# Two-layer transformer block: attention with gMLP, S5 mixer, routed experts

A Trainium2 kernel in Tile, and a series of changes to it. Each change is traced through the code, then its result is given.

The kernel keeps six token tiles of 1024 features in `self.X` and adds to them in place: `mixer0` with `attention`, then `moe`, then `mixer1`, which updates tiles `NCT` to `NT - 1`. Before an expert layer `ffn_in` scales each tile by its reciprocal RMS, applies the modulation, stores the rows to `fD` in DRAM and forms router logits in `lg`. `route` and `slot_table` turn the logits into per-expert gather and scatter indices, and `moe` runs each of 32 experts on 64 gathered rows, with further blocks under `tc.If` where an expert has more. Weight chunks rotate through four `wpool` and three `wx` slots, and `wload` makes each load after the first two depend on the load two before it. The build derives waits between engines from tile accesses, and a pool slot is given to a new tile only after every access to the old one.

## The inputs

The reference program's inputs, by name, type and shape:

~~~text
x: float32 [1, 512, 1024]
c: float32 [1, 1024]
ctx: float32 [1, 256, 1024]
c_ctx: float32 [1024]
w_mod: float32 [2, 1024, 6144]
b_mod: float32 [2, 6144]
norm_mix_g: float32 [2, 1024]
norm_ffn_g: float32 [2, 1024]
mix_w_in: float32 [1, 1024, 1792]
mix_w_out: float32 [1, 1024, 1024]
q_norm_g: float32 [1, 64]
k_norm_g: float32 [1, 64]
gmlp_norm_g: float32 [1, 512]
gmlp_w_spatial: float32 [1, 8, 128, 128]
gmlp_b_spatial: float32 [1, 8, 128]
s5_w_in: float32 [1, 1024, 512]
s5_a_re: float32 [1, 2, 32, 64]
s5_a_im: float32 [1, 2, 32, 64]
s5_log_dt: float32 [1, 2, 32]
s5_b_re: float32 [1, 2, 32, 64, 16]
s5_b_im: float32 [1, 2, 32, 64, 16]
s5_c_re: float32 [1, 2, 32, 16, 64]
s5_c_im: float32 [1, 2, 32, 16, 64]
s5_d: float32 [1, 512]
s5_w_glu: float32 [1, 512, 512]
s5_b_glu: float32 [1, 512]
s5_w_out: float32 [1, 512, 1024]
moe_w_group: float32 [2, 1024, 4]
moe_b_group: float32 [2, 4]
moe_w_router: float32 [2, 1024, 32]
moe_b_router: float32 [2, 32]
moe_w1: float32 [2, 32, 1024, 512]
moe_w3: float32 [2, 32, 1024, 512]
moe_w2: float32 [2, 32, 512, 1024]
final_norm_g: float32 [1024]
~~~

## The kernel

This version passes the check below. Parts that the changes do not touch are left out, as marked.

~~~python
from contextlib import ExitStack
import numpy as np
import concourse.bass as bass
import concourse.tile as tile
from concourse import mybir
from concourse._compat import with_exitstack
F32 = mybir.dt.float32
I32 = mybir.dt.int32
BF16 = mybir.dt.bfloat16
F32R = mybir.dt.float32r
AF = mybir.ActivationFunctionType
OP = mybir.AluOpType
AX = mybir.AxisListType
PSUM = bass.MemoryType.PSUM
DRAM = bass.MemoryType.DRAM
D = 1024
KD = 8
SEQ = 512
CTX = 256
NT = 6
NCT = 2
EPS = 1e-6
NW = 4
NX = 3
NX0 = 1
AHEAD = 2
GA = 3
def _constants():
# ... lines 29 to 32 left out
    c["slot"] = np.tile((r % 64).astype(np.float32)[None], (128, 1))
# ... lines 34 to 36 left out
    col = np.tile(np.arange(64), SEQ // 64).astype(np.float32)
# ... lines 38 to 54 left out
    c["g2"] = np.tile(np.array([4.0 - i for i in range(4)], np.float32)[None], (128, 1))
    c["e2"] = np.tile(np.array([8.0 - i for i in range(8)], np.float32)[None], (128, 1))
# ... lines 57 to 70 left out
_CONSTS, _COFF = _constants()
class Kernel:
    def __init__(self, tc, ctx, args):
# ... lines 74 to 76 left out
        self.wpool = ctx.enter_context(tc.tile_pool(name="wpool", bufs=NW))
        self.const = ctx.enter_context(tc.tile_pool(name="const", bufs=1))
        self.sm = ctx.enter_context(tc.tile_pool(name="sm", bufs=2))
        self.psA = ctx.enter_context(tc.tile_pool(name="psA", bufs=4, space=PSUM))
        self.psB = ctx.enter_context(tc.tile_pool(name="psB", bufs=2, space=PSUM))
        self.dram = ctx.enter_context(tc.tile_pool(name="dram", bufs=1, space=DRAM))
        self.evac_n = 0
        self.loads = []
    def pa(self, shape, name="pa"):
        t = self.psA.tile([128, 512], F32, name=name, tag="A")
        n = 1
        for s in shape[1:]:
            n *= s
        v = t[:shape[0], :n]
        if len(shape) == 3:
            v = v.rearrange("p (a b) -> p a b", a=shape[1])
        if len(shape) == 4:
            v = v.rearrange("p (a b c) -> p a b c", a=shape[1], b=shape[2])
        return v
    def pb(self, name="pb"):
        return self.psB.tile([128, 2, 512], F32, name=name, tag="B")
    def wload(self, src, shape, name="W", pool=None):
        w = (pool or self.wpool).tile([128, 4096], F32, name=name, tag="W")
        n = 1
        for s in shape:
            n *= s
        v = w[:, :n].rearrange("p (a b) -> p a b", a=shape[0])
        d = self.nc.sync.dma_start(v, src)
        if len(self.loads) >= AHEAD:
            self.tc.add_manual_dep(d.ins, self.loads[-AHEAD].ins.name,
                                   mybir.DependencyInfo(mybir.DependencyClass.Sync, mybir.DependencyReason.DATA),
                                   reason="loads in flight")
        self.loads.append(d)
        return v
    def evac(self, out, in_):
        self.evac_n += 1
        if self.evac_n % 2:
            self.nc.vector.tensor_copy(out, in_)
        else:
            self.nc.scalar.copy(out, in_)
    def split(self, hi, lo, x, eng=None):
        self.nc.scalar.copy(hi, x)
        (eng or self.nc.vector).tensor_sub(lo, x, hi)
    def wsplit(self, w, c0):
        t = self.wpool.tile([128, 2, KD, 256], F32R, name="Whl", tag="W")
# ... lines 122 to 125 left out
    def matmul3(self, p, a, b, start, stop):
        for i, (x, y) in enumerate(((0, 0), (0, 1), (1, 0))):
            self.nc.tensor.matmul(p, a[x], b[y], start=start and i == 0, stop=stop and i == 2)
    def rsqrt(self, ss, n, scale, name="rs"):
        nc, sm = self.nc, self.sm
        v = sm.tile([128, n], F32, name=name + "v", tag="rsv", bufs=1)
        nc.vector.tensor_scalar(v, ss, scale, EPS, op0=OP.mult, op1=OP.add)
        i = sm.tile([128, n], I32, name=name + "i", tag="rsi", bufs=1)
        nc.vector.tensor_single_scalar(i, v.bitcast(I32), 1, op=OP.arith_shift_right)
        j = sm.tile([128, n], I32, name=name + "j", tag="rsj", bufs=1)
        nc.vector.tensor_scalar(j, i, -1.0, 1597463007.0, op0=OP.mult, op1=OP.add)
        y = sm.tile([128, n], F32, name=name + "y", tag="rsy", bufs=2)
        t = sm.tile([128, n], F32, name=name + "t", tag="rst", bufs=1)
        src = j.bitcast(F32)
        for _ in range(3):
            nc.vector.tensor_mul(t, src, src)
            nc.vector.scalar_tensor_tensor(t, t, -0.5, v, op0=OP.mult, op1=OP.mult)
            nc.vector.scalar_tensor_tensor(y, t, 1.5, src, op0=OP.add, op1=OP.mult)
            src = y
        return y
    def rows_T(self, rows, nrows, n, name):
        nc = self.nc
        a = self.sm.tile([nrows * n, 128], F32, name=name + "r", tag="rowsT", bufs=1)
# ... lines 149 to 151 left out
        t = self.const.tile([128, nrows * n], F32, name=name)
        nc.vector.tensor_copy(t, p)
        return t
    def bcast(self, col, name="pbc"):
        p = self.pb(name)
        for kf in range(KD):
            self.nc.tensor.transpose(p[:, kf // 4, (kf % 4) * 128:(kf % 4 + 1) * 128],
                                     col[:, kf:kf + 1].to_broadcast([128, 128]), self.ident)
        return p
    def setup(self):
        nc, const = self.nc, self.const
        cc = self.sm.tile([16, 128], F32, name="cc", bufs=1)
        nc.sync.dma_start(cc[0:8], self.in_c.rearrange("o (k p) -> (o k) p", p=128))
        nc.sync.dma_start(cc[8:16], self.in_c_ctx.rearrange("(k p) -> k p", p=128))
        cp = const.tile([128, _CONSTS["cpack"].shape[1]], F32, name="cpack")
# ... lines 167 to 169 left out
        self.X = const.tile([128, NT, D], F32, name="X")
# ... lines 171 to 174 left out
        rows = self.sm.tile([96, 128], F32, name="bmr", tag="rowsT", bufs=1)
        nc.scalar.dma_start(rows, self.in_b_mod.rearrange("l (a p) -> (l a) p", p=128))
        grows = self.sm.tile([32, 128], F32, name="gr", bufs=1)
# ... lines 178 to 180 left out
        p = self.pa([128, 16])
        nc.tensor.transpose(p, cc, self.ident[:16, :16])
        self.sc = const.tile([128, KD, 32], F32, name="sc")
        nc.vector.memset(self.sc, 0.0)
        nc.vector.tensor_copy(self.sc[:, :, 0:2], p.rearrange("p (c k) -> p k c", c=2))
        p = self.pa([128, 128])
        nc.tensor.transpose(p[:, 0:96], rows, self.ident[:96, :96])
        nc.tensor.transpose(p[:, 96:128], grows, self.ident[:32, :32])
        bg = const.tile([128, 128], F32, name="bmT")
        nc.vector.tensor_copy(bg, p)
# ... lines 191 to 193 left out
        self.ss = const.tile([128, NT], F32, name="ssq")
        self.M = [const.tile([128, 6, KD, 2], F32, name=f"M{l}") for l in range(2)]
        nc.scalar.dma_start(cp[:, 128:], self.cpack[:, 128:])
        self.tri16 = const.tile([128, 128], BF16, name="tri16")
        nc.gpsimd.tensor_copy(self.tri16, self.c["tri"])
        self.ones16 = const.tile([128, 128], BF16, name="ones16")
        nc.gpsimd.memset(self.ones16, 1.0)
    def const_pack(self, pool, pack):
        t = pool.tile([128, _CONSTS[pack].shape[1]], F32, name=pack)
# ... lines 203 to 207 left out
    def adaln_piece(self, l, i, w):
# ... lines 209 to 214 left out
        s = self.sm.tile([128, 512], F32, name="adp", tag="adp")
        nc.scalar.copy(s, p)
        q = self.pa([128, 4, 4, 32])
        for b in range(4):
            nc.tensor.transpose(q[:, b].rearrange("p j c -> p (j c)"), s[:, b * 128:(b + 1) * 128], self.ident)
        v, h = divmod(i, 2)
        r = self.sm.tile([128, 4, 2], F32, name="adr", tag="adr")
        nc.vector.tensor_reduce(r, q[:, :, :, 0:2].rearrange("p b j c -> p b c j"), axis=AX.X, op=OP.add)
        ks = slice(4 * h, 4 * h + 4)
        nc.vector.tensor_add(self.M[l][:, v, ks], r, self.bm[:, l, v, ks][:, :, None].to_broadcast([128, 4, 2]))
    def stats(self, tiles):
        nc = self.nc
        n = len(tiles)
        ss = self.sm.tile([128, n], F32, name="ss")
        for i, t in enumerate(tiles):
            junk = self.pb("junk")
            nc.scalar.activation(junk.rearrange("p a n -> p (a n)"), self.X[:, t], AF.Square,
                                 accum_out=ss[:, i:i + 1])
        return self.rsqrt(ss, n, 1.0 / D)
    def square(self, t, pool):
        junk = pool.tile([128, D], BF16, name="junk", tag="junk", bufs=1)
        self.nc.scalar.activation(junk, self.X[:, t], AF.Square, accum_out=self.ss[:, t:t + 1])
    def scale1(self, l, v, g, name):
        t = self.const.tile([128, KD, 2], F32, name=name)
        self.nc.vector.scalar_tensor_tensor(t, self.M[l][:, v], 1.0, g[:, :, None].to_broadcast([128, KD, 2]),
                                            op0=OP.add, op1=OP.mult)
        return t
    def modulated_T(self, l, hT, rs, pool):
        nc = self.nc
        A = self.scale1(l, 1, self.gmix[l], f"Amix{l}")
        for cond, tiles in ((1, range(NCT)), (0, range(NCT, NT))):
            xh = []
            for t in tiles:
                h = pool.tile([128, D], F32, name="xh", tag="xh")
                eng = nc.vector if t % 2 else nc.gpsimd
                eng.tensor_scalar(h, self.X[:, t], rs[:, t:t + 1], None, op0=OP.mult)
                xh.append(h)
            n = len(xh) * 128
# ... lines 253 to 264 left out
    def start(self, hT, pool):
        nc = self.nc
        A = self.const.tile([128, KD, 2], F32, name="Amix0")
        S = self.M[0][:, 0]
        xh = [None] * NT
        for tiles in (range(NCT, NT), range(NCT)):
            rs = self.stats(tiles)
            for i, t in enumerate(tiles):
                xh[t] = pool.tile([128, D], F32, name="xh", tag="xh", bufs=NT)
                nc.vector.tensor_scalar(xh[t], self.X[:, t], rs[:, i:i + 1], None, op0=OP.mult)
        for half in range(2):
# ... lines 276 to 280 left out
            for kf in range(4 * half, 4 * half + 4):
                h = pool.tile([128, NT * 128], F32, name="ht", tag="ht", bufs=3)
# ... lines 283 to 295 left out
    def brow(self, pool, src, n, name):
        t = pool.tile([128, n], F32, name=name)
        self.nc.gpsimd.dma_start(t, bass.AP(tensor=src.tensor, offset=src.offset, ap=[[0, 128], [1, n]]))
        return t
    def rope_tables(self, pool, g, scale, name):
# ... lines 301 to 304 left out
        cg = pool.tile([128, 4, 64], F32, name=name + "c")
        sg = pool.tile([128, 4, 64], F32, name=name + "s")
# ... lines 307 to 315 left out
    def qk_norm(self, raw, H, tabs, pool, name):
        nc = self.nc
        gb, cg, sg = tabs
        ss = self.sm.tile([128, NT * H], F32, name=name + "ss", bufs=1)
        for t in range(NT):
            sq = pool.tile([128, H, 64], F32, name="sq", tag="sq", bufs=2)
# ... lines 322 to 324 left out
        def turn(t):
# ... lines 326 to 331 left out
            b = pool.tile([128, H, 64], F32, name="rb", tag="rb", bufs=1)
# ... lines 333 to 345 left out
    def mixer0(self):
# ... lines 347 to 349 left out
        with ExitStack() as outer:
            with tc.tile_pool(name="hTp", bufs=1, side="right") as hp_, ExitStack() as es:
                hT = hp_.tile([128, 2, KD, NT * 128], F32R, name="hT")
                with tc.tile_pool(name="xhp", bufs=1, side="right") as xp:
                    self.start(hT, xp)
                pool = outer.enter_context(tc.tile_pool(name="mx", bufs=1))
                V = pool.tile([128, NT, 128], F32, name="V")
                gT = pool.tile([128, 4, NT * 128], F32, name="gT")
                qraw = pool.tile([128, NT, 8, 64], F32, name="qraw")
                kraw = pool.tile([128, NT, 2, 64], F32, name="kraw")
                p2 = es.enter_context(tc.tile_pool(name="mx2", bufs=1, side="right"))
                lng = self.brow(p2, self.in_gmlp_norm_g[0], 512, "lng")
                bsp = p2.tile([128, 4, 128], F32, name="bsp")
# ... lines 363 to 368 left out
                wsp = p2.tile([128, 8, 128], F32, name="wsp")
# ... lines 370 to 372 left out
                W = self.wload(wi[:, :, 512:768], (KD, 256))
# ... lines 374 to 399 left out
                def gate(t):
                    vg = vgs[t] = p2.tile([128, 512], F32, name="vg", tag="vg", bufs=3)
# ... lines 402 to 405 left out
                    st = self.sm.tile([128, 6], F32, name="bst")
                    nc.vector.bn_stats(st, vg)
                    mv = self.sm.tile([128, 2], F32, name="mv")
# ... lines 409 to 435 left out
                def upart(i, j, between=None):
                    us = []
                    fs = slice(j * 128, (j + 1) * 128)
                    for n in range(2):
# ... lines 440 to 444 left out
                        u = pool.tile([128, 384], F32, name="u", tag="u", bufs=2)
# ... lines 446 to 453 left out
                pu = es.enter_context(tc.tile_pool(name="mx4", bufs=1, side="right"))
                kp = outer.enter_context(tc.tile_pool(name="mk", bufs=1))
                kT = kp.tile([128, 2, 2, NT * 128], F32R, name="kT")
                for t in range(NT):
                    k2 = pu.tile([128, 2, 2, 2, 64], F32R, name="k2", tag="k2", bufs=2)
# ... lines 459 to 471 left out
    def attention(self, qraw, kT, V, gT, wo, WO0):
        nc, tc = self.nc, self.tc
        with tc.tile_pool(name="wx0", bufs=NX0, side="right") as wx, \
                tc.tile_pool(name="mx3", bufs=1, side="right") as p3:
            WO1 = self.wload(wo[:, :, 512:1024], (KD, 512), pool=wx)
            WO = []
# ... lines 478 to 486 left out
            def keys(t):
                return NCT if t < NCT else NT
            def queries(t):
                q2 = p3.tile([128, 8, 2, 64], F32R, name="q2", tag="q2", bufs=1)
                self.split(q2[:, :, 0], q2[:, :, 1], qraw[:, t])
                qT = p3.tile([128, 8, 128], F32R, name="qT", tag="qT", bufs=2)
                for g in range(2):
                    p = self.pa([128, 4, 128], name="pq")
                    for i in range(4):
                        nc.tensor.transpose(p[:, i], q2[:, 4 * g + i].rearrange("p a d -> p (a d)").bitcast(F32),
                                            self.ident)
                    self.evac(qT[:, 4 * g:4 * g + 4], p)
                st[t] = dict(qT=qT, rsum=self.sm.tile([128, 8], F32, name="rsum"), P={}, PT={})
            def scores(t, h):
                o = st[t]
                na, nn = (2, 384) if keys(t) == NT else (1, 256)
                S = self.pb("S")
                for i in range(na):
                    for x in range(2):
                        nc.tensor.matmul(S[:, i, :nn], o["qT"][:, h], kT[:, h // 4, x, i * nn:(i + 1) * nn],
                                         start=(x == 0), stop=(x == 1))
                sv = S[:, 0:na, :nn]
                nm = self.sm.tile([128, 1], F32, name="nm", bufs=3)
                nc.vector.tensor_reduce(nm, sv, axis=AX.XY, op=OP.max, negate=True)
                P = p3.tile([128, NT * 128], F32, name="P", tag="P", bufs=2)
                nc.scalar.activation(P[:, :na * nn].rearrange("p (a n) -> p a n", a=na), sv, AF.Exp,
                                     bias=nm, accum_out=o["rsum"][:, h:h + 1])
                o["P"][h] = P
            def turn(t, h):
                o = st[t]
                PT = p3.tile([128, NT, 128], F32, name="PT", tag="PT", bufs=3)
# ... lines 518 to 534 left out
            def concat(t):
                o = st[t]
                rinv = self.sm.tile([128, 8], F32, name="rinv")
                nc.vector.reciprocal(rinv, o["rsum"])
                rb = p3.tile([128, 8, 64], F32, name="rb3", tag="rb3")
# ... lines 540 to 543 left out
                r = p3.tile([128, 4, 128], F32, name="rT", tag="rT")
                nc.scalar.copy(r, p)
                nc.vector.tensor_mul(r, o["ops"], r)
                cat = o["cat"] = p3.tile([128, 2, KD, 128], F32R, name="cat", tag="cat", bufs=1)
# ... lines 548 to 550 left out
            def out(t, n):
                cat = st[t]["cat"]
                cond = 1 if t < NCT else 0
                if cond not in Gs:
                    Gs[cond] = self.bvec(p3, 0, 2, cond, "gate")
                G = Gs[cond]
                p = self.pa([128, 512], name="py")
# ... lines 558 to 562 left out
                y = self.sm.tile([128, 512], F32, name="yg", tag="adp")
                nc.vector.tensor_mul(y, p, G[:, n * 512:(n + 1) * 512])
                xs = self.X[:, t, n * 512:(n + 1) * 512]
                nc.gpsimd.tensor_add(xs, xs, y)
                if n:
                    self.square(t, p3)
# ... lines 569 to 601 left out
    def bvec(self, pool, l, v, cond, name, bufs=1):
        p = self.bcast(self.M[l][:, v, :, cond])
        t = pool.tile([128, D], F32, name=name, tag=name, bufs=bufs)
        self.evac(t.rearrange("p (a n) -> p a n", a=2), p)
        return t
    def ffn_in(self, l, tiles, pool, fD, lg):
        nc = self.nc
        nt = len(tiles)
        t0 = tiles[0]
        wr = pool.tile([128, KD, 36], F32, name="wr")
        nc.scalar.dma_start(wr[:, :, 0:4], self.in_moe_w_group[l].rearrange("(k p) n -> p k n", p=128))
        nc.scalar.dma_start(wr[:, :, 4:36], self.in_moe_w_router[l].rearrange("(k p) n -> p k n", p=128))
        br = pool.tile([128, 36], F32, name="br")
        for src, a, n in ((self.in_moe_b_group[l], 0, 4), (self.in_moe_b_router[l], 4, 32)):
            nc.scalar.dma_start(br[:, a:a + n], bass.AP(tensor=src.tensor, offset=src.offset, ap=[[0, 128], [1, n]]))
        A = self.scale1(l, 4, self.gffn[l], f"Affn{l}")
        S = self.M[l][:, 3]
        rs = self.rsqrt(self.ss, NT, 1.0 / D)
        fT = pool.tile([128, KD, nt * 128], F32, name="fT")
        groups = [(0, NCT, NT - NCT)] + ([(1, 0, NCT)] if t0 == 0 else [])
        for cond, at, n in groups:
            xh = []
            for t in range(at, at + n):
                h = pool.tile([128, D], F32, name="fxh", tag="fxh", bufs=4)
                nc.vector.tensor_scalar(h, self.X[:, t], rs[:, t:t + 1], None, op0=OP.mult)
                xh.append(h)
            cs = slice((at - t0) * 128, (at - t0 + n) * 128)
            for kf in range(KD):
                p = self.pa([128, n * 128], name="pf")
                for i in range(n):
                    nc.tensor.transpose(p[:, i * 128:(i + 1) * 128], xh[i][:, kf * 128:(kf + 1) * 128], self.ident)
                a, b = A[:, kf, cond:cond + 1], S[:, kf, cond:cond + 1]
                if kf % 2:
                    nc.vector.tensor_scalar(fT[:, kf, cs], p, a, b, op0=OP.mult, op1=OP.add)
                else:
                    nc.scalar.activation(fT[:, kf, cs], p, AF.Identity, bias=b, scale=a)
            for i in range(at - t0, at - t0 + n):
                q = self.pa([128, 36], name="pl")
                for k in range(KD):
                    nc.tensor.matmul(q, fT[:, k, i * 128:(i + 1) * 128], wr[:, k], start=(k == 0), stop=(k == KD - 1))
                nc.vector.tensor_add(lg[:, i], q, br)
        def rows(i):
            p = self.pb("pfr")
            f = pool.tile([128, D], F32, name="f", tag="f", bufs=2)
            for k in range(KD):
                nc.tensor.transpose(p[:, k // 4, (k % 4) * 128:(k % 4 + 1) * 128], fT[:, k, i * 128:(i + 1) * 128],
                                    self.ident)
            nc.scalar.copy(f.rearrange("p (a n) -> p a n", a=2), p)
            nc.scalar.dma_start(fD[i * 256:(i + 1) * 256].rearrange("(p h) n -> p (h n)", h=2), f)
        for i in range(nt):
            rows(i)
    def first_max(self, pool, v, n, pref, name):
        nc = self.nc
        nt = v.shape[1]
        m = pool.tile([128, nt], F32, name=name + "m")
        nc.vector.tensor_reduce(m, v, axis=AX.X, op=OP.max)
        e = pool.tile([128, nt, n], F32, name=name + "e")
        nc.vector.tensor_tensor(e, v, m[:, :, None].to_broadcast([128, nt, n]), op=OP.is_equal)
        nc.vector.tensor_mul(e, e, pref[:, None, :].to_broadcast([128, nt, n]))
        q = pool.tile([128, nt], F32, name=name + "q")
        nc.vector.tensor_reduce(q, e, axis=AX.X, op=OP.max)
        nc.vector.tensor_tensor(e, e, q[:, :, None].to_broadcast([128, nt, n]), op=OP.is_equal)
        return m, e
    def route(self, lg, nt, pool, keep):
        nc = self.nc
        T = nt * 128
        gl = lg[:, :, 0:4]
        el = lg[:, :, 4:36].rearrange("p t (g e) -> p t g e", g=4)
        gm, gh = self.first_max(pool, gl, 4, self.c["g2"], "rg")
        gd = pool.tile([128, nt, 4], F32, name="gd")
        nc.vector.tensor_sub(gd, gl, gm[:, :, None].to_broadcast([128, nt, 4]))
        tmp = pool.tile([128, nt, 4, 8], F32, name="rtmp")
        nc.vector.tensor_mul(tmp, el, gh[:, :, :, None].to_broadcast([128, nt, 4, 8]))
        sel = pool.tile([128, nt, 8], F32, name="sel")
        nc.vector.tensor_reduce(sel, tmp.rearrange("p t g e -> p t e g"), axis=AX.X, op=OP.add)
        m1, h1 = self.first_max(pool, sel, 8, self.c["e2"], "r1")
        nc.vector.scalar_tensor_tensor(sel, h1, -3.0e38, sel, op0=OP.mult, op1=OP.add)
        m2, h2 = self.first_max(pool, sel, 8, self.c["e2"], "r2")
        dm = pool.tile([128, nt], F32, name="dm")
        nc.vector.tensor_sub(dm, m2, m1)
        nc.scalar.activation(gd, gd, AF.Exp)
        nc.scalar.activation(dm, dm, AF.Exp)
        oh = pool.tile([128, 2, nt, 32], F32, name="oh")
        for k, h in enumerate((h1, h2)):
            nc.vector.tensor_mul(oh[:, k].rearrange("p t (g e) -> p t g e", g=4),
                                 gh[:, :, :, None].to_broadcast([128, nt, 4, 8]),
                                 h[:, :, None, :].to_broadcast([128, nt, 4, 8]))
        ohs = pool.tile([128, nt, 32], BF16, name="ohs")
        nc.vector.tensor_add(ohs, oh[:, 0], oh[:, 1])
        p1 = self.pa([128, nt, 32])
        nc.tensor.matmul(p1, self.tri16, ohs, start=True, stop=True)
        p2 = self.pa([128, nt, 32])
        nc.tensor.matmul(p2, self.ones16, ohs, start=True, stop=True)
        cum = pool.tile([128, nt + 1, 32], F32, name="cum")
        nc.vector.memset(cum[:, 0], 0.0)
        for t in range(nt):
            nc.vector.tensor_add(cum[:, t + 1], cum[:, t], p2[:, t])
        cnt = keep.tile([128, 32], I32, name="cnt")
        nc.vector.tensor_copy(cnt, cum[:, nt])
        rank = pool.tile([128, nt, 32], F32, name="rank")
        nc.vector.tensor_add(rank, p1, cum[:, :nt])
        rk = keep.tile([128, 2, nt], F32, name="rk")
        for k in range(2):
            rt = pool.tile([128, nt, 32], F32, name="rt")
            nc.vector.tensor_mul(rt, rank, oh[:, k])
            nc.vector.tensor_reduce(rk[:, k], rt, axis=AX.X, op=OP.add)
        wk = pool.tile([128, 2, nt], F32, name="wk")
        gs = pool.tile([128, nt], F32, name="gs")
        nc.vector.tensor_reduce(gs, gd, axis=AX.X, op=OP.add)
        g2 = pool.tile([128, nt], F32, name="gs2")
        nc.vector.scalar_tensor_tensor(g2, dm, 1.0, gs, op0=OP.add, op1=OP.mult)
        nc.vector.reciprocal(wk[:, 0], g2)
        nc.vector.tensor_mul(wk[:, 1], wk[:, 0], dm)
        R = keep.tile([128, 2, nt, 32, 2], F32, name="R")
        tokc = self.c["tok"]
        for k in range(2):
            tk = pool.tile([128, nt], F32, name="tk")
            nc.vector.tensor_scalar(tk, tokc[:, :nt], float(k * T), None, op0=OP.add)
            nc.vector.tensor_mul(R[:, k, :, :, 0], oh[:, k], tk[:, :, None].to_broadcast([128, nt, 32]))
            nc.gpsimd.tensor_mul(R[:, k, :, :, 1], oh[:, k], wk[:, k][:, :, None].to_broadcast([128, nt, 32]))
        return cnt, rk, R
    def slot_table(self, pool, rk, R, nt, base, experts, name):
        nc = self.nc
        T = nt * 128
        e0, ne = experts
        p = self.pa([128, 2 * ne], name="ptab")
        for k in range(2):
            r = pool.tile([128, nt], F32, name=name + "r", tag="tbr", bufs=2)
            if isinstance(base, float):
                nc.vector.tensor_scalar(r, rk[:, k], base, None, op0=OP.subtract)
            else:
                nc.vector.tensor_scalar(r, rk[:, k], base, None, op0=OP.subtract)
            a = pool.tile([128, nt, 128], F32, name=name + "a", tag="tba", bufs=2)
            nc.vector.tensor_tensor(a, self.c["slot"][:, None, :].to_broadcast([128, nt, 128]),
                                    r[:, :, None].to_broadcast([128, nt, 128]), op=OP.is_equal)
            for t in range(nt):
                nc.tensor.matmul(p, a[:, t], R[:, k, t, e0:e0 + ne].rearrange("p e c -> p (e c)"),
                                 start=(k == 0 and t == 0), stop=(k == 1 and t == nt - 1))
        tab = pool.tile([128, ne, 2], F32, name=name + "t", tag=name + "t")
        nc.vector.tensor_copy(tab.rearrange("p e c -> p (e c)"), p)
        v = tab[:, :, 0]
        em = pool.tile([128, ne], F32, name=name + "em", tag="tbem")
        nc.vector.tensor_scalar(em, v, 0.0, self.c["far"], op0=OP.is_equal, op1=OP.mult)
        k2 = pool.tile([128, ne], F32, name=name + "k2", tag="tbk2")
        nc.vector.tensor_scalar(k2, v, float(T), 2.0 * T, op0=OP.is_gt, op1=OP.mult)
        z = pool.tile([128, ne], F32, name=name + "z", tag="tbz")
        nc.vector.tensor_scalar(z, v, 1.0, 2.0, op0=OP.subtract, op1=OP.mult)
        nc.vector.scalar_tensor_tensor(z, z, self.c["half"], em, op0=OP.add, op1=OP.add)
        si = pool.tile([128, ne], I32, name=name + "s", tag=name + "s")
        nc.vector.tensor_copy(si, z)
        gi = pool.tile([128, ne], I32, name=name + "g", tag=name + "g")
        nc.vector.tensor_sub(gi, z, k2)
        return gi, si, tab[:, :, 1]
    def gather(self, pool, gi, T, fD):
        xg = self.xgs[self.xgn % len(self.xgs)]
        self.xgn += 1
# ... lines 758 to 761 left out
    def gathered_T(self, pool, xg, tag="xT", bufs=2):
        nc = self.nc
        p = self.pa([128, 4, 128], name="pxT")
        for j in range(4):
            nc.tensor.transpose(p[:, j], xg[:, j * 128:(j + 1) * 128], self.ident)
        xT = pool.tile([128, 4, 128], F32, name="xT", tag=tag, bufs=bufs)
        nc.scalar.copy(xT, p)
        return xT
    def expert_block(self, pool, W, xT, si, wt, T, yD, between=None):
        nc = self.nc
        W1, W3, W2 = W
        ph = [self.pa([128, 256], name=f"ph{w}") for w in range(2)]
        for w, Wx in enumerate((W1, W3)):
            for k in range(KD):
                lhs = xT[:, k % 4, (k // 4) * 64:(k // 4) * 64 + 64]
                for n in range(2):
                    nc.tensor.matmul(ph[w][64 * n:64 * n + 64], lhs, Wx[:, k, n * 256:(n + 1) * 256],
                                     start=(k == 0), stop=(k == KD - 1), tile_position=(0, 64 * n))
        h = pool.tile([128, 256], F32, name="h", tag="h", bufs=2)
        nc.scalar.activation(h, ph[0], AF.Silu)
        for q in range(2):
            qs = slice(q * 128, (q + 1) * 128)
            nc.vector.tensor_mul(h[:, qs], h[:, qs], ph[1][:, qs])
        if between is not None:
            between()
        hT = []
        for q in range(2):
            p = self.pa([128, 128], name="phT")
            nc.tensor.transpose(p, h[:, q * 128:(q + 1) * 128], self.ident)
            t = pool.tile([128, 128], F32, name="hT", tag="hT", bufs=4)
            nc.vector.tensor_copy(t, p)
            hT.append(t)
        py = self.pa([128, 512], name="py")
        for i, k in enumerate((0, 2, 1, 3)):
            lhs = hT[k % 2][:, (k // 2) * 64:(k // 2) * 64 + 64]
            for n in range(2):
                nc.tensor.matmul(py[64 * n:64 * n + 64], lhs, W2[:, k, n * 512:(n + 1) * 512],
                                 start=(i == 0), stop=(i == 3), tile_position=(0, 64 * n))
        y = pool.tile([128, 512], F32, name="y", tag="y", bufs=4)
        nc.vector.tensor_scalar(y, py, wt, None, op0=OP.mult)
        nc.gpsimd.indirect_dma_start(out=yD, out_offset=bass.IndirectOffsetOnAxis(ap=si, axis=0), in_=y,
                                     in_offset=None, bounds_check=4 * T - 1, oob_is_err=False)
    def moe(self, l, tiles):
        nc, tc = self.nc, self.tc
        nt = len(tiles)
        T = nt * 128
        w13 = [self.in_moe_w1[l], self.in_moe_w3[l]]
        w2 = self.in_moe_w2[l]
        fD = self.dram.tile([2 * T, 512], F32, name=f"fD{l}")
        yD = self.dram.tile([4 * T, 512], F32, name=f"yD{l}")
        with tc.tile_pool(name="moek", bufs=1) as keep, ExitStack() as es:
            lg = keep.tile([128, nt, 36], F32, name="lg")
            wx = es.enter_context(tc.tile_pool(name="wx", bufs=NX))
            chunks = []
            def load_next():
                i = len(chunks)
                if i == 96:
                    return
                e, c = divmod(i, 3)
                sh = (KD, 512) if c < 2 else (4, 1024)
                src = (w13[c] if c < 2 else w2)[e].rearrange("(k p) n -> p k n", p=128)
                pool_ = self.wpool if i % (NW + NX) < NW else wx
                chunks.append(self.wload(src, sh, pool=pool_))
            for _ in range(NW + NX):
                load_next()
            with tc.tile_pool(name="moer", bufs=1, side="right") as rp:
                with tc.tile_pool(name="moef", bufs=1, side="right") as fp:
                    self.ffn_in(l, tiles, fp, fD, lg)
                cnt, rk, R = self.route(lg, nt, rp, keep)
            pool = es.enter_context(tc.tile_pool(name="moe", bufs=1))
            self.xgs = [pool.tile([128, 512], F32, name=f"xg{i}") for i in range(GA + 1)]
            self.xges = [pool.tile([128, 512], F32, name=f"xge{i}") for i in range(3)]
            self.xgn = 0
            for x in self.xgs + self.xges:
                nc.gpsimd.memset(x, 0.0)
            tabs = [self.slot_table(pool, rk, R, nt, 64.0 * b, (0, 32), f"tb{b}") for b in range(2)]
            xT = [None] * 33
            ns = {}
            def more(e):
                n = ns[e] = nc.values_load(cnt[0:1, e:e + 1], min_val=0, max_val=T)
                with tc.If(n > 64):
                    self.gather_x(self.xges[e % 3], tabs[1][0][:, e:e + 1], T, fD)
            gi = tabs[0][0]
            xgs = {e: self.gather(pool, gi[:, e:e + 1], T, fD) for e in range(GA)}
            xT[0] = self.gathered_T(pool, xgs[0])
            more(0)
            more(1)
            for e in range(32):
                W = chunks[3 * e:3 * e + 3]
                _, si, wt = tabs[0]
                def ahead(e=e):
                    if e + 1 < 32:
                        xT[e + 1] = self.gathered_T(pool, xgs[e + 1])
                if e + GA < 32:
                    xgs[e + GA] = self.gather(pool, gi[:, e + GA:e + GA + 1], T, fD)
                self.expert_block(pool, W, xT[e], si[:, e:e + 1], wt[:, e:e + 1], T, yD, ahead)
                if e + 2 < 32:
                    more(e + 2)
                n = ns.pop(e)
                with tc.If(n > 64):
                    g1, s1, w1 = tabs[1]
                    x1 = self.gathered_T(pool, self.xges[e % 3], "xTe", 1)
                    self.expert_block(pool, W, x1, s1[:, e:e + 1], w1[:, e:e + 1], T, yD)
                    with tc.If(n > 128):
                        with tc.For_i(128, n, 64) as i:
                            bt = pool.tile([128, 1], F32, name="bt")
                            nc.gpsimd.dma_start(bt, self.rankbase[bass.ds(i, 1), :].rearrange("o p -> p o"))
                            g, s, w = self.slot_table(pool, rk, R, nt, bt, (e, 1), "tbx")
                            x1 = self.gathered_T(pool, self.gather_x(self.xges[e % 3], g, T, fD), "xTe", 1)
                            self.expert_block(pool, W, x1, s, w, T, yD)
                for _ in range(3):
                    load_next()
            es.close()
            with tc.tile_pool(name="comb", bufs=1) as pool:
                for t in tiles:
                    cond = 1 if t < NCT else 0
                    i = t - tiles[0]
                    G = self.bvec(pool, l, 5, cond, "gate5", bufs=1)
                    ys = []
                    for k in range(2):
                        y = pool.tile([128, D], F32, name="yk", tag="yk", bufs=4)
# ... lines 883 to 886 left out
                    nc.vector.tensor_add(self.X[:, t], self.X[:, t], ys[0])
    def gather_x(self, xg, gi, T, fD):
        self.nc.gpsimd.indirect_dma_start(out=xg, out_offset=None, in_=fD,
                                          in_offset=bass.IndirectOffsetOnAxis(ap=gi, axis=0),
                                          bounds_check=2 * T - 1, oob_is_err=False)
        return xg
    def exp32(self, pool, x, P, n, name):
        nc = self.nc
        t = {k: pool.tile([P, n], F32, name=name + k) for k in ("x", "k", "r", "q", "s")}
        ki = pool.tile([P, n], I32, name=name + "ki")
        k1 = pool.tile([P, n], I32, name=name + "k1")
# ... lines 898 to 919 left out
    def wrap(self, pool, th, n, name):
        v = self.nc.vector
        ki = pool.tile([128, n], I32, name=name + "ki")
        k = pool.tile([128, n], F32, name=name + "k")
        r = pool.tile([128, n], F32, name=name + "r")
# ... lines 925 to 944 left out
    def s5_params(self, pool):
# ... lines 946 to 948 left out
        for nm in ("Bbr", "Bbi", "Cr", "Ci"):
            out[nm] = pool.tile([128, 32, 16], F32, name=nm)
        for nm in ("LEr", "LEi", "LPr", "LPi"):
            out[nm] = pool.tile([128, 32, 8], F32, name=nm)
        for nm in ("R8", "c8", "s8"):
            out[nm] = pool.tile([128, 32], F32, name=nm)
        with tc.tile_pool(name="s5t", bufs=1) as tp:
            rows = tp.tile([32, 3, 128], F32, name="rows")
            nc.gpsimd.dma_start(rows[:, 0], self.in_s5_a_re[0].rearrange("d (a g) n -> (d a) (g n)", g=2))
            nc.gpsimd.dma_start(rows[:, 1], self.in_s5_a_im[0].rearrange("d (a g) n -> (d a) (g n)", g=2))
            ldt = tp.tile([32, 2], F32, name="ldt")
# ... lines 960 to 965 left out
            prm = tp.tile([128, 3, 32], F32, name="prm")
# ... lines 967 to 970 left out
            T = {k: tp.tile([128, 32], F32, name="s5" + k) for k in
# ... lines 972 to 995 left out
            pw = [tp.tile([128, 9, 32], F32, name=f"pw{i}") for i in range(2)]
# ... lines 997 to 1027 left out
            for nm, (src, pick) in raw.items():
                t = tp.tile([32, 2048], F32, name="bc", tag="bc", bufs=2)
# ... lines 1030 to 1040 left out
                else:
                    o = tp.tile([128, 32, 16], F32, name="raw" + nm)
# ... lines 1043 to 1050 left out
            tmp = tp.tile([128, 32, 16], F32, name="btmp")
# ... lines 1052 to 1070 left out
    def s5_prep(self, s, prm, pool, dD):
# ... lines 1072 to 1076 left out
        def pair(L, B, neg, name, eng):
# ... lines 1078 to 1081 left out
            er = pool.tile(sh, F32, name=name + "r", tag=name + "r", bufs=1)
            ei = pool.tile(sh, F32, name=name + "i", tag=name + "i", bufs=1)
            t = pool.tile(sh, F32, name=name + "t", tag="EPt", bufs=1)
# ... lines 1085 to 1093 left out
        rc = pool.tile([128, 4, 96], F32, name="rc", tag="rc", bufs=1)
        rs = pool.tile([128, 4, 96], F32, name="rs_", tag="rs_", bufs=1)
        w = pool.tile([128, 2, 4], F32, name="rw", tag="rw")
        t2 = pool.tile([128, 2, 4], F32, name="rt2", tag="rt2")
# ... lines 1098 to 1101 left out
        tr_ = pool.tile([128, 4, 64], F32, name="rtt", tag="rtt")
# ... lines 1103 to 1119 left out
        for ri, E in enumerate((Er, Ei)):
# ... lines 1121 to 1123 left out
            W = pool.tile([128, 4, 128], F32, name=f"W{ri}", tag=f"W{ri}")
# ... lines 1125 to 1131 left out
        KK = []
        for d in range(2):
# ... lines 1134 to 1143 left out
            k = pool.tile([128, 64], F32, name=f"KK{d}", tag=f"KK{d}")
            nc.scalar.copy(k, p)
            KK.append(k)
        Tm = pool.tile([128, 4, 8, 16], F32, name="Tm", tag="Tm")
# ... lines 1148 to 1157 left out
    def mixer1(self):
        nc, tc = self.nc, self.tc
        v, g = nc.vector, nc.gpsimd
        L = 1
        with ExitStack() as es:
            for i in range(4, 12):
                self.adaln_piece(1, i, self.adaln_load(1, i))
            prm = self.s5_params(es.enter_context(tc.tile_pool(name="s5p", bufs=1)))
            hs = es.enter_context(ExitStack())
            hp = hs.enter_context(tc.tile_pool(name="s5h", bufs=1, side="right"))
            hT = hp.tile([128, KD, NT * 128], F32, name="hT1")
            rs = self.stats(range(NT))
            with tc.tile_pool(name="xhp1", bufs=4, side="right") as xp:
                self.modulated_T(L, hT, rs, xp)
            pool = es.enter_context(tc.tile_pool(name="s5", bufs=1))
            self.const_pack(pool, "cs5")
            dD = pool.tile([16, 512], F32, name="dD")
# ... lines 1175 to 1179 left out
            U = pool.tile([128, 32, 96], F32, name="U")
            Ur = pool.tile([128, 32, 96], F32, name="Ur")
            with hs:
                W = self.wload(self.in_s5_w_in[0].rearrange("(k p) n -> p k n", p=128), (KD, 512))
                with tc.tile_pool(name="s5u", bufs=1, side="right") as up:
                    u = up.tile([96, 32, 8, 16], F32, name="u")
# ... lines 1186 to 1200 left out
            yp = es.enter_context(tc.tile_pool(name="s5y", bufs=1))
            yg = yp.tile([128, 8, 16, 16], F32, name="yg")
            with tc.tile_pool(name="s5s", bufs=1) as sp:
                self.c2 = [sp.tile([128, 4, 32], F32, name=f"c2{i}") for i in range(2)]
                H2 = [sp.tile([128, 4, 2, 2, 64], F32, name=f"H2{i}") for i in range(1)]
# ... lines 1206 to 1214 left out
            with tc.tile_pool(name="s5g", bufs=1) as sp:
                gT = sp.tile([128, 4, 8, 64], F32, name="gT")
# ... lines 1217 to 1225 left out
                mT = sp.tile([128, 4, 64, 8], F32, name="mT")
                wg = self.wpool.tile([128, 4096], F32, name="wg", tag="W")[:, :2048].rearrange("p (a n) -> p a n", a=4)
                wov = self.wpool.tile([128, 4096], F32, name="wo5", tag="W").rearrange("p (a n) -> p a n", a=4)
# ... lines 1229 to 1234 left out
                wgp = sp.tile([128, 4, 4, 8, 16], F32, name="wgp")
# ... lines 1236 to 1239 left out
                for b in range(2):
                    for h in range(2):
# ... lines 1242 to 1247 left out
                        sg = sp.tile([128, 512], F32, name="sg", tag="sg", bufs=2)
                        nc.scalar.activation(sg, p, AF.Sigmoid, bias=bglu[:, kt:kt + 1])
                        v.tensor_mul(mT[:, kt].rearrange("p c j -> p j c"), gT[:, kt],
                                     sg.rearrange("p (j c) -> p j c", j=8))
                G = self.bvec(sp, L, 2, 0, "gate1")
                for t in range(4):
                    for n in range(2):
# ... lines 1255 to 1258 left out
                        y = self.sm.tile([128, 512], F32, name="yg1", tag="adp")
                        v.tensor_mul(y, p, G[:, n * 512:(n + 1) * 512])
                        xs = self.X[:, NCT + t, n * 512:(n + 1) * 512]
                        g.tensor_add(xs, xs, y)
                    self.square(NCT + t, sp)
    def s5_bglu(self, pool):
        nc = self.nc
        a = self.sm.tile([4, 128], F32, name="bgr", tag="rowsT", bufs=1)
        for b in range(2):
            for h in range(2):
                sv = self.in_s5_b_glu[0].rearrange("(b a h q) -> b h a q", b=2, a=8, h=2)[b, h]
                nc.gpsimd.dma_start(a[2 * b + h:2 * b + h + 1].rearrange("o (a q) -> o a q", a=8), sv[None])
        p = self.pa([128, 4])
        nc.tensor.transpose(p, a, self.ident[:4, :4])
        t = pool.tile([128, 4], F32, name="bglu")
        nc.vector.tensor_copy(t, p)
        return t
    def s5_slice(self, s, o, prm, U, Ur, H2, py, sp):
# ... lines 1277 to 1279 left out
        V = []
# ... lines 1281 to 1290 left out
        z = [sp.tile(sh, F32, name=f"z{i}", tag=f"z{i}") for i in range(2)]
        t = [sp.tile(sh, F32, name=f"zt{i}", tag=f"zt{i}") for i in range(2)]
# ... lines 1293 to 1298 left out
        for x in range(4):
            R = prm["R8"][:, 4 * s + x:4 * s + x + 1].to_broadcast([128, 96])
# ... lines 1301 to 1303 left out
        a = [sp.tile([128, 4, 64], F32, name=f"za{i}", tag=f"za{i}") for i in range(4)]
# ... lines 1305 to 1328 left out
    def final(self):
        nc = self.nc
        with self.tc.tile_pool(name="fin", bufs=1) as pool:
            gb = self.brow(pool, self.in_final_norm_g, D, "gb")
            o = self.out.rearrange("o (t p) d -> (o t) p d", p=128)
            for t in range(4):
                rs = self.stats([NCT + t])
                y = pool.tile([128, D], F32, name="yo", tag="yo", bufs=2)
# ... lines 1337 to 1346 left out
def kernel_body(ctx, tc, args):
    k = Kernel(tc, ctx, args)
    k.build()
_INS = ['x', 'c', 'ctx', 'c_ctx', 'w_mod', 'b_mod', 'norm_mix_g', 'norm_ffn_g', 'mix_w_in', 'mix_w_out',
# ... lines 1351 to 1354 left out
def kernel(**inputs):
# ... lines 1356 to 1362 left out
    for name in _INS:
        a = _np.ascontiguousarray(inputs[name])
        arrays[f"in_{name}_dram"] = a
        args[f"in_{name}"] = nc.dram_tensor(f"in_{name}_dram", a.shape, _mybir.dt.from_np(a.dtype),
                                            kind="ExternalInput").ap()
    for name, a in _CONSTS.items():
        arrays[f"c_{name}_dram"] = a
        args[name] = nc.dram_tensor(f"c_{name}_dram", a.shape, _mybir.dt.from_np(a.dtype),
                                    kind="ExternalInput").ap()
    args["out"] = nc.dram_tensor("out_0_dram", (1, 512, 1024), _mybir.dt.float32, kind="ExternalOutput").ap()
# ... lines 1373 to 1377 left out
~~~

## The check

Each version is built for the chip and then run in the instruction-level simulator with its race detector on. The run must end, and the outputs must be finite and agree with the reference within bounds. A version can fail by a data race (a PSUM bank conflict among them), a semaphore race, a deadlock, NaN or inf, wrong values, a read of memory that it has not written, or a refusal by the build. The simulator fills memory that was never written with NaN and refuses most reads of bytes that still belong to an earlier tile. Tile gives a tile its slot at its first write; tiles of one tag take their slots in the order in which the code first writes them, while other ready work may be reordered; a deadlock over slots is found when the kernel is built.

## Change 1, to the kernel above

~~~diff
--- before.py
+++ after.py
@@ -1260,7 +1260,6 @@
                         v.tensor_mul(y, p, G[:, n * 512:(n + 1) * 512])
                         xs = self.X[:, NCT + t, n * 512:(n + 1) * 512]
                         g.tensor_add(xs, xs, y)
-                    self.square(NCT + t, sp)
     def s5_bglu(self, pool):
         nc = self.nc
         a = self.sm.tile([4, 128], F32, name="bgr", tag="rowsT", bufs=1)
~~~

The change removes the call `self.square(NCT + t, sp)` from the end of each token tile's output loop in `mixer1`. Two things are to be checked: whether every column of `self.ss` that `rsqrt` reads in the second `ffn_in` has been written by then, and whether the columns that scale tiles `NCT` to `NT - 1` there hold sums of squares of `self.X` as `mixer1` leaves it.

`square` fills one column per call through `accum_out=self.ss[:, t:t + 1]`. In `attention` the call `self.square(t, p3)` under `if n:` is kept, and the first `ffn_in` already passes all `NT` = 6 columns to `rsqrt` before `mixer1` touches any. Every column therefore holds a finite, written number when the second `ffn_in` reads it.

Columns 2 to 5 hold sums taken when `attention` finished each tile. After that `moe` runs `nc.vector.tensor_add(self.X[:, t], self.X[:, t], ys[0])`, and `mixer1` runs `g.tensor_add(xs, xs, y)` on `self.X[:, NCT + t, ...]` for four tiles and both halves. The deleted call followed those two halves and renewed column `NCT + t`.

The second `ffn_in` now multiplies the new `self.X[:, t]` by the reciprocal RMS of an older one. The scaled part of `fT` is off by a per-token factor while the shift `S` and bias `br` are not, so the logits move and `first_max` can pick another expert. The same wrongly scaled rows go to `fD` and through `AF.Silu`. The result is finite, and tiles 2 to 5, which `final` writes out, carry wrong values.

Verdict: it gives wrong values.

Result: the version gave wrong values.

~~~text
output 0 (1, 512, 1024): relative error 2.052e-02 (under 2e-2 is asked for); farthest at (0, 501, 586): -27.926816940307617 for -3.4683384895324707
~~~

## Change 2, to the kernel above

~~~diff
--- before.py
+++ after.py
@@ -609,47 +609,38 @@
         nt = len(tiles)
         t0 = tiles[0]
         wr = pool.tile([128, KD, 36], F32, name="wr")
-        nc.scalar.dma_start(wr[:, :, 0:4], self.in_moe_w_group[l].rearrange("(k p) n -> p k n", p=128))
-        nc.scalar.dma_start(wr[:, :, 4:36], self.in_moe_w_router[l].rearrange("(k p) n -> p k n", p=128))
+        nc.gpsimd.dma_start(wr[:, :, 0:4], self.in_moe_w_group[l].rearrange("(p k) n -> p k n", k=KD))
+        nc.gpsimd.dma_start(wr[:, :, 4:36], self.in_moe_w_router[l].rearrange("(p k) n -> p k n", k=KD))
         br = pool.tile([128, 36], F32, name="br")
         for src, a, n in ((self.in_moe_b_group[l], 0, 4), (self.in_moe_b_router[l], 4, 32)):
-            nc.scalar.dma_start(br[:, a:a + n], bass.AP(tensor=src.tensor, offset=src.offset, ap=[[0, 128], [1, n]]))
+            nc.gpsimd.dma_start(br[:, a:a + n], bass.AP(tensor=src.tensor, offset=src.offset, ap=[[0, 128], [1, n]]))
         A = self.scale1(l, 4, self.gffn[l], f"Affn{l}")
-        S = self.M[l][:, 3]
-        rs = self.rsqrt(self.ss, NT, 1.0 / D)
-        fT = pool.tile([128, KD, nt * 128], F32, name="fT")
-        groups = [(0, NCT, NT - NCT)] + ([(1, 0, NCT)] if t0 == 0 else [])
-        for cond, at, n in groups:
-            xh = []
-            for t in range(at, at + n):
-                h = pool.tile([128, D], F32, name="fxh", tag="fxh", bufs=4)
-                nc.vector.tensor_scalar(h, self.X[:, t], rs[:, t:t + 1], None, op0=OP.mult)
-                xh.append(h)
-            cs = slice((at - t0) * 128, (at - t0 + n) * 128)
-            for kf in range(KD):
-                p = self.pa([128, n * 128], name="pf")
-                for i in range(n):
-                    nc.tensor.transpose(p[:, i * 128:(i + 1) * 128], xh[i][:, kf * 128:(kf + 1) * 128], self.ident)
-                a, b = A[:, kf, cond:cond + 1], S[:, kf, cond:cond + 1]
-                if kf % 2:
-                    nc.vector.tensor_scalar(fT[:, kf, cs], p, a, b, op0=OP.mult, op1=OP.add)
-                else:
-                    nc.scalar.activation(fT[:, kf, cs], p, AF.Identity, bias=b, scale=a)
-            for i in range(at - t0, at - t0 + n):
-                q = self.pa([128, 36], name="pl")
-                for k in range(KD):
-                    nc.tensor.matmul(q, fT[:, k, i * 128:(i + 1) * 128], wr[:, k], start=(k == 0), stop=(k == KD - 1))
-                nc.vector.tensor_add(lg[:, i], q, br)
-        def rows(i):
-            p = self.pb("pfr")
+        vec = {}
+        for t in sorted(tiles, key=lambda t: (t < NCT, t)):
+            i = t - t0
+            cond = 1 if t < NCT else 0
+            if cond not in vec:
+                p = self.bcast(A[:, :, cond])
+                a = pool.tile([128, D], F32, name="ffA", tag="ffA", bufs=1)
+                self.evac(a.rearrange("p (a n) -> p a n", a=2), p)
+                vec[cond] = (a, self.bvec(pool, l, 3, cond, "ffS", bufs=1))
+            a, s = vec[cond]
+            rs = self.stats([t])
             f = pool.tile([128, D], F32, name="f", tag="f", bufs=2)
+            nc.vector.scalar_tensor_tensor(f, self.X[:, t], rs[:, 0:1], a, op0=OP.mult, op1=OP.mult)
+            nc.gpsimd.tensor_add(f, f, s)
+            nc.gpsimd.dma_start(fD[i * 256:(i + 1) * 256].rearrange("(p h) n -> p (h n)", h=2), f)
+            p = self.pb()
+            fT = pool.tile([128, 2, 512], F32, name="fT", tag="fT", bufs=2)
             for k in range(KD):
-                nc.tensor.transpose(p[:, k // 4, (k % 4) * 128:(k % 4 + 1) * 128], fT[:, k, i * 128:(i + 1) * 128],
-                                    self.ident)
-            nc.scalar.copy(f.rearrange("p (a n) -> p a n", a=2), p)
-            nc.scalar.dma_start(fD[i * 256:(i + 1) * 256].rearrange("(p h) n -> p (h n)", h=2), f)
-        for i in range(nt):
-            rows(i)
+                nc.tensor.transpose(p[:, k // 4, (k % 4) * 128:(k % 4 + 1) * 128], f[:, k::KD], self.ident)
+            nc.vector.tensor_copy(fT[:, 0], p[:, 0])
+            nc.scalar.copy(fT[:, 1], p[:, 1])
+            q = self.pa([128, 36])
+            for k in range(KD):
+                nc.tensor.matmul(q, fT[:, k // 4, (k % 4) * 128:(k % 4 + 1) * 128], wr[:, k], start=(k == 0),
+                                 stop=(k == KD - 1))
+            nc.vector.tensor_add(lg[:, i], q, br)
     def first_max(self, pool, v, n, pref, name):
         nc = self.nc
         nt = v.shape[1]
~~~

The change rewrites `ffn_in` to build each token tile's modulated rows directly with broadcast vectors and `stats`, then transpose strided columns for the router. Two things are to be checked: whether `f[:, k::KD]` and the `(p k)` layout of `wr` pair the same feature on each partition, and whether the single `ffA` and `ffS` slots are refilled only after the last tile of the earlier `cond` has read them.

Slice `f[:, k::KD]` has 128 columns, and its column p is feature 8p + k. Its transpose puts that feature on partition p. The layout `"(p k) n -> p k n", k=KD` gives `wr[p, k]` row 8p + k of the weight. The Trainium skill, "TensorE: Matmul & The Clock Gate", states that a matmul is `lhsT.T @ rhs`, so partition p meets partition p. Block k goes to `p[:, k // 4, (k % 4) * 128:...]`, is copied to the same place in `fT` and read from there; k from 0 to 7 covers all 1024 features once. `bcast` lays feature 128·kf + j at column 128·kf + j, the order of `self.X`.

Over six tiles the key `(t < NCT, t)` visits tiles 2, 3, 4, 5 and then 0, 1, so `cond` changes once. The second `ffA` and `ffS` are first written after tile 5's `scalar_tensor_tensor` and `tensor_add` in code, and their slots wait for those reads. Nothing later indexes `vec[0]`. Tile 5's reads need only earlier writes, so this wait closes no circle, and each tile's `rs` comes from `stats` on the current `self.X`.

Verdict: it passes the check.

Result: the version passed the check.

## Change 3, to the kernel above

~~~diff
--- before.py
+++ after.py
@@ -564,8 +564,6 @@
                 nc.vector.tensor_mul(y, p, G[:, n * 512:(n + 1) * 512])
                 xs = self.X[:, t, n * 512:(n + 1) * 512]
                 nc.gpsimd.tensor_add(xs, xs, y)
-                if n:
-                    self.square(t, p3)
             steps = [(t, h) for t in order for h in range(8)]
             queries(order[0])
             scores(*steps[0])
~~~

The change removes the `self.square(t, p3)` call that followed the second half of each tile's residual update in `attention`. Two things are to be checked: whether all `NT` columns of `self.ss` have been written with sums for the current `self.X` when the first `ffn_in` passes them to `rsqrt`, and whether the calls of `square` in `mixer1` cover every column that the second `ffn_in` reads.

`self.ss` is the tile `const.tile([128, NT], F32, name="ssq")`, and `square` writes one of its six columns per call through `accum_out=self.ss[:, t:t + 1]`. The deleted call in `out(t, n)` ran once per tile, at `n` = 1, after `nc.gpsimd.tensor_add(xs, xs, y)` had finished the second half of the row. It was the call that came before the first `ffn_in`. There, `rs = self.rsqrt(self.ss, NT, 1.0 / D)` opens with `nc.vector.tensor_scalar(v, ss, scale, EPS, op0=OP.mult, op1=OP.add)`, which reads all 128 × 6 elements. The calls in `mixer1` come later in the code, so this read has no write to wait for and meets bytes that nothing has filled.

In `mixer1`, `self.square(NCT + t, sp)` runs for `t` in `range(4)` and covers columns 2 to 5. The second `ffn_in` also passes all six columns, so columns 0 and 1 would be unwritten there too. That fault is second, because the first `ffn_in` stands earlier. The simulator refuses the read of `ssq`; a chip would scale every token by a reciprocal root of whatever the bytes held.

Verdict: it reads memory that it has not written, or goes out of bounds.

Result: the version read memory that it had not written, or went out of bounds.

~~~text
RuntimeError: Attempt to read data for sbuf tensor ssq_100 (id: 13) accessed memory that's uninitialized
~~~
